# A change to a kernel

A Trainium2 kernel in Tile. Each change is traced through the code before it is run; then its result is given, and at the end why.

## The inputs

From the reference program:

~~~python
D_MODEL = 1024
BATCH = 1
SEQ = 512
DEPTH = 2
CHUNK = 64
N_EVEN = (DEPTH + 1) // 2
N_ODD = DEPTH // 2
EPS = 1e-6
POOL_WIDTH = D_MODEL // 2
POOL_WINDOWS = (2, 4, 8, 16)
POOL_N_GROUPS = len(POOL_WINDOWS)
POOL_GROUP = POOL_WIDTH // POOL_N_GROUPS
ATT_HEAD_DIM = 64
ATT_HEADS = (D_MODEL // 2) // ATT_HEAD_DIM
ATT_WIDTH = ATT_HEADS * ATT_HEAD_DIM
ATT_PREV_CHUNKS = 8
REL_CLIP = 256
MIX_IN = POOL_WIDTH + 3 * ATT_WIDTH
MIX_OUT = POOL_WIDTH + ATT_WIDTH
SSM_EXPAND = 2
SSM_D_INNER = SSM_EXPAND * D_MODEL
SSM_HEAD_DIM = 64
SSM_HEADS = SSM_D_INNER // SSM_HEAD_DIM
SSM_GROUPS = 8
SSM_HEADS_PER_GROUP = SSM_HEADS // SSM_GROUPS
SSM_D_STATE = 128
SSM_D_CONV = 4
SSM_CONV_DIM = SSM_D_INNER + 2 * SSM_GROUPS * SSM_D_STATE
SSM_IN = SSM_D_INNER + SSM_CONV_DIM + SSM_HEADS
DT_MIN = 0.001
DT_MAX = 0.1
MOE_GROUPS = 4
MOE_EXPERTS_PER_GROUP = 8
MOE_EXPERTS = MOE_GROUPS * MOE_EXPERTS_PER_GROUP
MOE_TOP_K = 2
MOE_D_FF = D_MODEL // 8
N_EVEN_2 = (DEPTH + 1) // 2
def setup_inputs(seed=0):
    out = dict(first_inputs(seed))
    for name, value in second_inputs(seed + 1).items():
        if name != "x":
            out[name + "_2"] = value
    return out
def setup_inputs(seed=0):
    import zlib
    import numpy as np
    out = dict(_drawn_inputs(seed))
    spreads = {}
    factors = {'pool_scale': 3.438,
     'rel_bias': 4.537,
     'ssm_conv_b': 5.634,
     'ssm_norm_w': 2.728,
     'moe_b_group': 6.864,
     'moe_b_expert': 6.677,
     'ev_q_norm_2': 8.0,
     'ev_k_norm_2': 8.0,
     'ev_v_norm_2': 3.865,
     'od_a_re_2': 64.0,
     'od_log_dt_2': 18.171,
     'od_b_re_2': 29.136,
     'od_b_im_2': 28.168,
     'od_c_re_2': 29.672,
     'od_c_im_2': 29.168,
     'ffn_conv_b_2': 3.437,
     'od_a_im_2': 6.325}
    for name, (base, spread) in spreads.items():
        noise = np.random.default_rng([zlib.crc32(name.encode()), seed]).standard_normal(out[name].shape)
        drawn = base * np.exp(spread * noise) if base else spread * noise
        out[name] = __import__('jax').numpy.asarray(drawn.astype(out[name].dtype))
    for name, factor in factors.items():
        out[name] = (out[name] * factor).astype(out[name].dtype)
    return out
~~~

## The kernel

This version passes the check below. Parts that the changes do not touch are left out, as marked.

~~~python
import math
from contextlib import ExitStack
import numpy as np
import concourse.bass as bass
import concourse.tile as tile
from concourse import mybir
F32 = mybir.dt.float32
F32R = mybir.dt.float32r
I32 = mybir.dt.int32
AF = mybir.ActivationFunctionType
ALU = mybir.AluOpType
PSUM = bass.MemoryType.PSUM
DRAM = bass.MemoryType.DRAM
ADD, MUL, SUB, MAX, MIN = ALU.add, ALU.mult, ALU.subtract, ALU.max, ALU.min
T = 512
# ... lines 16 to 35 left out
    at = 0
# ... lines 37 to 109 left out
def _build(ctx, tc, A, out, dbg, upto, cap):
    nc = tc.nc
    V, S, G, PE = nc.vector, nc.scalar, nc.gpsimd, nc.tensor
    def pool(stack, name, **kw):
        return stack.enter_context(tc.tile_pool(name=name, bufs=1, reuse_waits="tile", **kw))
# ... lines 115 to 117 left out
    pp = pool(ctx, "psum", space=PSUM)
    dp = pool(ctx, "dram", space=DRAM)
    def tl(p, shape, tag, bufs=1, dt=F32):
        return p.tile(list(shape), dt, name=tag, tag=tag, bufs=bufs)
# ... lines 122 to 124 left out
    def ps_(tag="ps", bufs=3):
        return tl(pp if tag in ("ps", "pm") else phase["px"], [128, T], tag, bufs)
# ... lines 127 to 144 left out
    before = tl(cp, [128, 128], "before")
    V.tensor_scalar(before, jp, 0.0, None, op0=ALU.is_gt)
# ... lines 147 to 158 left out
    same = tl(cp, [128, 128], "same")
    V.tensor_scalar(same, ji, 0.0, None, op0=ALU.is_equal)
# ... lines 161 to 172 left out
    def split(src, hi, lo, scale=None, eng=V):
        if scale is None:
            S.activation(hi, src, AF.Copy)
            eng.tensor_tensor(lo, src, hi.bitcast(F32), op=SUB)
        else:
            S.activation(hi, src, AF.Copy, scale=scale)
# ... lines 179 to 281 left out
    def sumsq(srcs, scale=None):
# ... lines 283 to 292 left out
        for a in accs:
            sts.append(ps_("pm", 2))
# ... lines 295 to 297 left out
    def rstd_of(st, n=1024.0, eps=EPS, w=4, tag="rs"):
# ... lines 299 to 305 left out
    def bcast(y, tag="rb", bufs=1, p_=None, r=None):
        p = ps_("pm", 2)
# ... lines 308 to 313 left out
        S.activation(r, p, AF.Copy)
# ... lines 315 to 328 left out
    def ada(l, seg, eng, ap, p=None, lag=0):
# ... lines 330 to 343 left out
        st = ps_("pm", 2)
# ... lines 345 to 348 left out
    def ada_now(l, seg, p):
# ... lines 350 to 358 left out
        S.activation(rs, r, AF.Copy)
        st = ps_("pm", 2)
# ... lines 361 to 388 left out
    def v_rows(vT, vt, c):
        p = ps_("pm", 2)
# ... lines 391 to 393 left out
    def attend(ap, c, q):
        qT, kT, vt = q["q"], q["k"], q["vt"]
        sm, pts = {}, {}
        def scores(i, h):
            w = 128 * (i + 1)
            pb = 64 * h
            sp = ps_("pa", 2)
            PE.matmul(sp[:, :w], qT[pb:pb + 64, i * 128:w], kT[pb:pb + 64, :w], start=True, stop=True)
# ... lines 402 to 412 left out
        def turned(i, h):
            w = 128 * (i + 1)
            s = sm.pop((i, h))
            tp = ps_("pm", 2)
# ... lines 417 to 419 left out
            S.activation(pt[:, :w], tp[:, :w], AF.Copy)
# ... lines 421 to 438 left out
    def mixer0(rb, mp):
        with ExitStack() as st:
            phase["px"] = pool(st, "px0", space=PSUM)
# ... lines 442 to 453 left out
            pw = tl(ap, [128, 4, 128], "pw")
            nc.sync.dma_start(pw, A["pool_w"])
# ... lines 456 to 458 left out
            def pooled(g):
                ps = ps_()
                PE.matmul(ps, pw[:, g], ys[g], start=True, stop=True)
                mixed[g] = hl(op, 16, ps, C("psc", g))
            for g in range(4):
                w = 2 << g
                u = f_()
                S.activation(u, flow(acts), AF.Copy)
# ... lines 467 to 490 left out
            def inner(c, q):
                def v_of(p):
                    v = q["v"] = f_()
                    S.activation(v, p, AF.Copy)
                def k_of(p):
                    k = q["k"] = tl(ap, [128, T], "k", 2)
                    S.activation(k, p, AF.Copy)
                def q_of(p):
                    a = q["q"] = tl(ap, [128, T], "q", 2)
                    S.activation(a, p, AF.Copy, scale=0.125)
# ... lines 501 to 551 left out
    def ple_proj(l, p, done, after, later):
# ... lines 553 to 559 left out
        for n in range(8):
# ... lines 561 to 565 left out
            S.activation(t, lin(A[f"w_pp{l}"][n], acts), AF.Copy, scale=0.5)
# ... lines 567 to 571 left out
    def moe_begin(l, mp):
# ... lines 573 to 576 left out
        bq = ps_("pm", 2)
# ... lines 578 to 580 left out
        lp = ps_("pm", 2)
        def feed(c):
            h = f_()
            S.activation(h, xs[c], AF.Copy, scale=mod(l, 4, c))
# ... lines 585 to 587 left out
    def moe(l, mp, lp, br):
        with ExitStack() as st:
            phase["px"] = pool(st, f"pxm{l}", space=PSUM)
# ... lines 591 to 600 left out
            for q in range(2):
# ... lines 602 to 605 left out
                S.activation(shift[:, q * 512:(q + 1) * 512], p, AF.Copy)
            rate = rstd_of(sumsq(xs))
            lT = tl(ep, [128, T], "lT")
            ready = S.activation(lT, lp, AF.Copy)
            lq = ps_("pm", 2)
# ... lines 611 to 616 left out
            def row(i):
                for q in range(2):
                    p = ps_("pm" if q else "pa", 2)
# ... lines 620 to 622 left out
                    S.activation(hr[i][:, q * 512:(q + 1) * 512], p, AF.Copy, scale=rate[:, i:i + 1])
# ... lines 624 to 718 left out
            ready = V.tensor_tensor(Qw, io[:, None, 0:8].to_broadcast([128, 8, 8]), tf[:, :, None].to_broadcast([128, 8, 8]),
# ... lines 720 to 732 left out
            qp = ps_("pm", 2)
# ... lines 734 to 748 left out
            def second(w2, hd, v):
                for q in range(2):
# ... lines 751 to 756 left out
                    if q:
                        S.activation(o, pv, AF.Copy)
# ... lines 759 to 762 left out
            def begin(e, ws=None):
# ... lines 764 to 768 left out
                S.activation(hh, win, AF.Copy)
# ... lines 770 to 789 left out
            def turned(hd):
                p = ps_("pm", 2)
                PE.transpose(p[:, 0:128], hd, ident)
                ht = tl(ep, [128, 128], "ht", 2)
                S.activation(ht, p[:, 0:128], AF.Copy)
                return ht
            ws = weights(A["w_ex"][l, 0])
            for t in range(8):
# ... lines 798 to 801 left out
                for q in range(2):
                    p = ps_("pm" if q else "pa", 2)
# ... lines 804 to 806 left out
                    if q:
                        S.activation(o, pv, AF.Copy)
# ... lines 809 to 874 left out
            for q in range(2):
                for t in range(8):
                    p = ps_("pa" if t % 2 else "pm", 2)
# ... lines 878 to 882 left out
                    else:
                        g = half(rows, t)
                        if t % 2:
                            S.activation(g, p, AF.Copy, scale=w)
# ... lines 887 to 897 left out
            st_, m, parts = ps_("pm", 2), 8 if l else 4, []
# ... lines 899 to 961 left out
    def mixer1(mp):
        with ExitStack() as st:
            phase["px"] = pool(st, "px1", space=PSUM)
# ... lines 965 to 975 left out
            tp = ps_("pm", 2)
# ... lines 977 to 987 left out
            cp_ = ps_("pm", 2)
            PE.matmul(cp_[:, :128], upto_m, l1, start=True, stop=True)
            V.tensor_copy(dr[:, :, 1], cp_[:, :128].rearrange("p (i h) -> p i h", i=4))
            tp = ps_("pm", 2)
# ... lines 992 to 999 left out
            def conv(ci, ps):
                c = tl(ap, [128, T], "cv", 7)
                S.activation(c, ps, AF.Identity, scale=hw[:, 3, ci:ci + 1], bias=hw[:, 4, ci:ci + 1])
                for d in (1, 2, 3):
                    V.scalar_tensor_tensor(c[:, d:], ps[:, :T - d], hw[:, 3 - d, ci:ci + 1], c[:, d:], op0=MUL, op1=ADD)
# ... lines 1005 to 1014 left out
            def inner(g):
                q = {}
                for n, ci in enumerate((16 + g, 24 + g, 2 * g, 2 * g + 1)):
                    ps = flow(acts)
                    yield q
                    q["BCXY"[n]] = conv(ci, ps)
            def turn_b(g, q):
                bp = ps_("pm", 2)
# ... lines 1023 to 1026 left out
            def turn_x(g, q):
                xd = q["xd"] = tl(ap, [128, 4, 4, 64], "xd", 1)
                for i in range(4):
                    xp = ps_("pm", 2)
# ... lines 1031 to 1043 left out
            def recur(g, q):
# ... lines 1045 to 1083 left out
                for i in range(4):
# ... lines 1085 to 1087 left out
                    if i < 3:
                        sp = ps_("pm", 2)[:, :256]
# ... lines 1090 to 1122 left out
            def project(g0, n, between=None, last=False):
# ... lines 1124 to 1173 left out
    w_d = tl(dp, [128, 32, 2, 128], "w_d")
# ... lines 1175 to 1177 left out
    def s5_factors(op, ap):
# ... lines 1179 to 1190 left out
            for c in parts:
                V.scalar_tensor_tensor(r, kf, -c, r, op0=MUL, op1=ADD)
        def series(o, z, cs):
            V.tensor_scalar(o, z, cs[-1], cs[-2], op0=MUL, op1=ADD)
            for c in cs[-3::-1]:
                V.tensor_tensor(o, o, z, op=MUL)
                V.tensor_scalar(o, o, c, None, op0=ADD)
        def exp_of(o, z):
            V.tensor_scalar(z, z, -87.0, 88.0, op0=MAX, op1=MIN)
            reduce(z, math.log(2.0), (0.693359375, -2.1219444e-4))
            series(o, z, [1.0 / math.factorial(n) for n in range(11)])
            V.tensor_scalar(ki, kf, 127.0, 8388608.0, op0=ADD, op1=MUL)
            V.tensor_tensor(o, o, ki.bitcast(F32), op=MUL)
        dt = n_("s_dt")
        exp_of(dt, od[:, 2])
        mag, ph = n_("s_mag", p=op), n_("s_ph")
        tt(ph, lr, dt, MUL)
        exp_of(mag, ph)
        tt(ph, li, dt, MUL)
        reduce(ph, math.pi / 2, (1.5703125, 4.8351287841796875e-4, 3.139164786504813e-7))
        sn, cn = n_("s_sn"), n_("s_cn")
        tt(q2, ph, ph, MUL)
        series(sn, q2, [(-1.0) ** n / math.factorial(2 * n + 1) for n in range(8)])
        tt(sn, sn, ph, MUL)
        series(cn, q2, [(-1.0) ** n / math.factorial(2 * n) for n in range(9)])
        V.tensor_scalar(ki, ki, 3, None, op0=ALU.bitwise_and)
        V.tensor_copy(kf, ki)
        ec, es = n_("s_ec"), n_("s_es")
        for e, n in ((ec, 0.0), (es, 1.0)):
            V.tensor_scalar(e, kf, n, None, op0=ALU.is_equal)
            V.tensor_scalar(q, kf, n + 2.0, None, op0=ALU.is_equal)
            tt(e, e, q, SUB)
        pw = n_("s_pw", (128, 32, 9, 2), op)
        uc, us = n_("s_uc", p=op), n_("s_us", p=op)
        tt(uc, cn, ec, MUL)
        tt(q, sn, es, MUL)
        tt(uc, uc, q, SUB)
        tt(us, sn, ec, MUL)
        tt(q, cn, es, MUL)
        tt(us, us, q, ADD)
        ar, ai = n_("s_ar"), n_("s_ai")
        tt(ar, uc, mag, MUL)
        tt(ai, us, mag, MUL)
        den, t = n_("s_den"), n_("s_t")
        tt(den, lr, lr, MUL)
        tt(t, li, li, MUL)
        tt(den, den, t, ADD)
        V.reciprocal(den, den)
        nr, cr, ci = n_("s_nr"), n_("s_cr", p=op), n_("s_ci", p=op)
        V.tensor_scalar(nr, ar, -1.0, None, op0=ADD)
        tt(cr, nr, lr, MUL)
        tt(t, ai, li, MUL)
        tt(cr, cr, t, ADD)
        tt(cr, cr, den, MUL)
        tt(ci, ai, lr, MUL)
        tt(t, nr, li, MUL)
        tt(ci, ci, t, SUB)
        tt(ci, ci, den, MUL)
        V.memset(pw[:, :, 0, 0], 1.0)
        V.memset(pw[:, :, 0, 1], 0.0)
        for m in range(1, 9):
            p0, p1 = pw[:, :, m - 1, 0], pw[:, :, m - 1, 1]
            tt(pw[:, :, m, 0], p0, ar, MUL)
            tt(t, p1, ai, MUL)
            tt(pw[:, :, m, 0], pw[:, :, m, 0], t, SUB)
            tt(pw[:, :, m, 1], p0, ai, MUL)
            tt(t, p1, ar, MUL)
            tt(pw[:, :, m, 1], pw[:, :, m, 1], t, ADD)
        pr = n_("s_pr", (128, 32, 8, 2), op)
        for m in range(8):
            V.tensor_copy(pr[:, :, 7 - m], pw[:, :, m])
        for _ in range(3):
            tt(mag, mag, mag, MUL)
            tt(q, us, us, MUL)
            tt(us, uc, us, MUL)
            tt(us, us, us, ADD)
            tt(uc, uc, uc, MUL)
            tt(uc, uc, q, SUB)
        z = n_("s_z", (128, 112))
        V.memset(z, 0.0)
# ... lines 1271 to 1277 stand in the diff
            gq = slice(4 * q, 4 * q + 4)
            om = tl(ap, [128, 4, 4, 16], "s_om", 2)
            G.dma_start(om, A["od_m"][:, :, gq])
            x = tl(ap, [128, 4, 9, 16], "s_x")
            def cmul(re, im, pr, pi_, mr, mi, x, nmi=None):
                tt(re, pr, mr, MUL)
                tt(x, pi_, mi, MUL)
                tt(re, re, x, SUB)
                tt(im, pr, mi if nmi is None else nmi, MUL)
                tt(x, pi_, mr, MUL)
                tt(im, im, x, ADD if nmi is None else SUB)
            def wide(a, shape):
                return a[:, :, :, None].to_broadcast(shape)
            bf = tl(ap, [128, 144], "s_bb", 2)
            G.memset(bf[:, 128:], 0.0)
            bb = bf[:, 0:128].rearrange("p (a e c) -> p a e c", a=2, e=4)
            xb = tl(ap, [128, 4, 16], "s_xb")
            csh = [128, 4, 16]
            cmul(bb[:, 0], bb[:, 1], cr[:, gq, None].to_broadcast(csh), ci[:, gq, None].to_broadcast(csh),
                 om[:, 0], om[:, 1], xb)
            gsh, vsh = [128, 4, 8, 16], [128, 4, 9, 16]
            gr, gi_ = tl(ap, [128, 4, 16, 8], "s_gr", 2), tl(ap, [128, 4, 16, 8], "s_gi", 2)
            cmul(gr.rearrange("p g c l -> p g l c"), gi_.rearrange("p g c l -> p g l c"), wide(pb[:, gq, :, 0], gsh), wide(pb[:, gq, :, 1], gsh),
                 bb[:, 0, :, None, :].to_broadcast(gsh), bb[:, 1, :, None, :].to_broadcast(gsh), x[:, :, 0:8])
            vr, vi = tl(ap, vsh, "s_vr", 2), tl(ap, vsh, "s_vi", 2)
            G.tensor_scalar(xb, om[:, 3], -1.0, 0.0, op0=MUL, op1=ADD)
            cmul(vr, vi, wide(pw[:, gq, :, 0], vsh), wide(pw[:, gq, :, 1], vsh),
                 om[:, 2, :, None, :].to_broadcast(vsh), om[:, 3, :, None, :].to_broadcast(vsh), x,
                 xb[:, :, None, :].to_broadcast(vsh))
            for a, v in ((0, vr), (1, vi)):
                G.dma_start(v_d[:, gq, a].rearrange("p g (m c) -> p g m c", c=16), v[:, :, 1:9])
            tb = tl(ap, [128, 3, 4, 64], "s_tab")
            xt = x.rearrange("p a b c -> p (a b c)").rearrange("p (a c) -> p a c", a=4)
            G.tensor_copy(tb[:, 0, :, 0], uc[:, gq])
            G.tensor_copy(tb[:, 1, :, 0], us[:, gq])
            for b in range(6):
                n = 1 << b
                sh = [128, 4, n]
                cmul(tb[:, 0, :, n:2 * n], tb[:, 1, :, n:2 * n], tb[:, 0, :, n - 1:n].to_broadcast(sh),
                     tb[:, 1, :, n - 1:n].to_broadcast(sh), tb[:, 0, :, 0:n], tb[:, 1, :, 0:n], xt[:, :, 0:n])
            G.tensor_copy(tb[:, 2], mag[:, gq, None].to_broadcast([128, 4, 64]))
# ... lines 1319 to 1337 stand in the diff
                        PE.matmul(p[32 * e:32 * e + 32, 0:128],
                                  bf[pr, (4 * a + e) * 16:(4 * a + e) * 16 + 32],
                                  m[pr, e, 0:8].rearrange("p m c -> p (m c)"), start=(a == 0), stop=(a == 1))
                S.activation(k[:, ab], p[:, 0:128], AF.Copy)
            for e in range(4):
                g0 = 16 * (q // 2) + 4 * (q % 2) + e
                nc.scalar.dma_start(k_d[g0:g0 + 9:8, :, 112:240].rearrange("g c m -> c g m"), k[32 * e:32 * e + 16])
            yield
    def s5_begin(ap):
        us, U = [], []
        for c in range(8):
            u = tl(ap, [128, 8, 64], f"u{c}")
            V.tensor_scalar(u.rearrange("p t j -> p j t"), xs[c].rearrange("p (j t) -> p j t", t=8), C("nm_1", c), None,
                            op0=MUL)
            nc.sync.dma_start(u_d[8 * c:8 * c + 8].rearrange("g c t j -> (g c) (t j)"), u.rearrange("p t j -> p (t j)"))
            us.append(u)
            if c % 2:
                x = tl(ap, [128, 16, 64], f"U{c // 2}")
                nc.sync.dma_start(x, u_d[8 * c - 8:8 * c + 8].rearrange("g c t j -> (c t) g j"))
                U.append(x)
        return us, U
    def s5_load(wq, q):
        if loaded:
            return loaded.pop(0)
        w = tl(wq, [128, 8, 2, 128], "w5", 4)
        e = nc.sync if q > 1 else G
        e.dma_start(w, w_d[:, 8 * q:8 * q + 8])
        tb = tl(wq, [128, 3, 8, 64], "tab", 2)
        e.dma_start(tb, tab_d[:, :, 8 * q:8 * q + 8])
        return w, tb
    loaded = []
    def mixer3(us, U, wq, hp):
        with ExitStack() as st:
            phase["px"] = pool(st, "px3", space=PSUM)
            ap = pool(st, "mix3")
            bp = pool(st, "s5")
            order = st.enter_context(ExitStack())
            order.enter_context(tc.manual_schedule(engines={mybir.EngineType.PE}))
            acts = []
            y = rstd_of(sumsq(xs))
            yj = tl(ap, [128, 4, 16], "yj")
            V.tensor_tensor(yj, block[:, None, :].to_broadcast([128, 4, 16]), y[:, :, None].to_broadcast([128, 4, 16]), op=MUL)
            rp = ps_("pm", 2)
            PE.matmul(rp[:, 0:64], same, yj.rearrange("p i j -> p (i j)"), start=True, stop=True)
            rj = tl(ap, [128, 64], "rj")
            V.tensor_copy(rj, rp[:, 0:64])
            last = []
            def rates(q):
                with tc.issue_after(last[-1]):
                    for c in (2 * q, 2 * q + 1):
                        G.tensor_tensor(us[c], us[c], rb.rearrange("p (j t) -> p t j", t=8), op=MUL)
            def blocks(q):
                if q:
                    with tc.issue_after(last[-1]) if q > 2 else ExitStack():
                        G.tensor_tensor(U[q], U[q], rj[:, None, :].to_broadcast([128, 16, 64]), op=MUL)
                else:
                    for h in range(2):
                        o = U[q].rearrange("p (b e) j -> p b e j", b=2)[:, :, 4 * h:4 * h + 4]
                        V.tensor_tensor(o, o, rj[:, None, None, :].to_broadcast([128, 2, 4, 64]), op=MUL)
                w, tb = s5_load(wq, q)
                s = []
                for a in range(2):
                    p = ps_("pb", 1) if a and q % 2 else ps_()
                    for e in range(8):
                        for ab in range(2):
                            PE.matmul(p[64 * ab:64 * ab + 64, e * 64:e * 64 + 64], w[:, e, a, 64 * ab:64 * ab + 64],
                                      U[q][:, 8 * ab + e], start=True, stop=True)
                    s.append(p)
                return s, tb
            def states(s, tb, gs=8):
                tr, ti, rr = (tb[:, i].rearrange("p g j -> p (g j)") for i in range(3))
                X = tl(bp, [128, 2, 8, 64], "X", 2)
                V.memset(X[:, :, :, 0:1], 0.0)
                b = [tl(bp, [128, T], f"b{a}", 2) for a in range(2)]
                m = [f_() for a in range(2)]
                for g0 in range(0, 8, gs):
                    c, g = slice(g0 * 64, (g0 + gs) * 64), slice(g0, g0 + gs)
                    for a in range(2):
                        o, n = b[a][:, c], m[a][:, c]
                        V.tensor_tensor(o, s[a][:, c], tr[:, c], op=MUL)
                        V.tensor_tensor(n, s[1 - a][:, c], ti[:, c], op=MUL)
                        V.tensor_tensor(o, o, n, op=SUB if a else ADD)
                        V.tensor_tensor_scan(o, rr[:, c], o, 0.0, op0=MUL, op1=ADD)
                    v = [y.rearrange("p (g j) -> p g j", g=8)[:, g, :63] for y in b + m]
                    for a in range(2):
                        eng = V if a else G
                        eng.tensor_tensor(X[:, a, g, 1:], v[a], tb[:, 0, g, :63], op=MUL)
# ... lines 1425 to 1431 left out
            sides = [slice(64 * ab, 64 * ab + 64) for ab in range(2)]
# ... lines 1433 to 1440 left out
            def outputs(q, tm, v, X):
                o = tl(bp, [128, 8, 8, 16], "o5", 2)
                for e in range(8):
                    if e % 4 == 0:
                        p = ps_("py", 2)
                    for ab in range(2):
                        PE.matmul(p[sides[ab], e % 4 * 128:e % 4 * 128 + 128], U[q][:, 8 * ab + e], tm[:, 8 * ab + e],
                                  start=True, stop=False)
                    for a in range(2):
                        for ab in range(2):
                            PE.matmul(p[sides[ab], e % 4 * 128:e % 4 * 128 + 128], X[sides[ab], a, e],
                                      v[sides[ab], e, a], start=False, stop=(a == 1))
                    if e % 4 == 3:
                        S.activation(o[:, :, e - 3:e + 1].rearrange("p t e c -> p e t c"),
                                     p.rearrange("p (e t c) -> p e t c", e=4, t=8), AF.Copy)
                return o
            def gelus(q, o):
                cs = (2 * q, 2 * q + 1)
                for h in range(2):
                    p = ps_("pm", 2)
                    for t in range(4):
                        PE.transpose(p[:, t * 128:t * 128 + 128], o[:, 4 * h + t].rearrange("p e c -> p (e c)"), ident)
                    for ab, c in enumerate(cs):
                        u = us[c][:, 4 * h:4 * h + 4]
                        V.scalar_tensor_tensor(u, u, C("sd", c), p.rearrange("p (t a j) -> p t a j", t=4, a=2)[:, :, ab],
                                               op0=MUL, op1=ADD)
                for c in cs:
                    y = us[c].rearrange("p t j -> p (t j)")
# ... lines 1469 to 1492 left out
            for n in range(3):
                for a in range(2):
                    early.append(lin(A["w_gl"][8 * a + n][:, :512], acts[:4], last=False,
                                     ps=ps_("pb", 1) if n + a == 3 else ps_("py", 2) if n == 2 or n + a == 2 else None))
# ... lines 1497 to 1504 left out
            ready = iter(early)
            gl = each([A["w_gl"][8 * a + n] for n in range(3, 8) for a in range(2)], acts)
            for n in range(8):
                if n < 3:
                    pa, pb = next(ready), next(ready)
                else:
                    pa, pb = next(gl)[1], next(gl)[1]
                t = f_()
                S.activation(t, pb, AF.Tanh, scale=0.5)
# ... lines 1514 to 1519 left out
    def mixer2(sp, hf):
        with ExitStack() as st:
            phase["px"] = pool(st, "px2", space=PSUM)
# ... lines 1523 to 1543 left out
            def forget():
# ... lines 1545 to 1553 left out
                tp = ps_("pm", 2)
# ... lines 1555 to 1563 left out
                kp = ps_("pm", 2)
# ... lines 1565 to 1572 left out
                tp = ps_("pm", 2)
# ... lines 1574 to 1585 left out
            def inner(c, q):
# ... lines 1587 to 1595 left out
                    q["at"] = V.tensor_tensor(v, p, rb, op=MUL)
# ... lines 1597 to 1600 left out
                st_ = ps_("pm", 2)
# ... lines 1602 to 1607 left out
                S.activation(ye, y[:, :, None].to_broadcast([128, 16, 64]), AF.Copy)
                yield
                yield from vs
            def heads(c, q):
                for a in range(2):
                    p = ps_("pm", 2)
# ... lines 1614 to 1628 left out
                    def bias(i, b=b, bd=bd):
                        r = [(0, 128 * i, b[:, :128 * i])] if i else []
                        return r + [(128 * i, 128 * (i + 1), bd[:, i])]
                    q["bias"].append(bias)
                yield
                att = attend(ap, c, q)
                next(att)
                v_rows(q["v"], vt, c)
                yield
                if c == 0:
                    bcast(r12[:, 0:4], r=rb1)
                for _ in att:
                    yield
                    n, o = divmod(after[0], 2)
                    if n < 8 and o == 0:
                        with tc.issue_after(q["at"].ins):
                            V.scalar_tensor_tensor(xs[n], xs[n], C("fin", n), rb1, op0=MUL, op1=MUL)
                    after[0] += 1
                mixed[4 + c] = hl(hp, 8, q["o"])
            ws = tl(ap, [128, 4, 128], "ws")
            nc.scalar.dma_start(ws, A["w_sp"])
            V.tensor_tensor(ws, ws, upto_m[:, None, :].to_broadcast([128, 4, 128]), op=MUL)
            bs = tl(ap, [128, 4, 128], "bs")
            nc.scalar.dma_start(bs, A["b_sp"].partition_broadcast(128))
            def gated(g, q):
                def gelu_of(n):
                    def then(p):
                        t = q[n] = f_()
                        V.tensor_tensor(t, p, rb, op=MUL)
                        S.activation(t, t, AF.Gelu_apprx_tanh)
                    return then
                yield from flowing(acts, gelu_of("v"))
                us = flowing(acts, gelu_of("u"))
                next(us)
                p = ps_("pm", 2)
                for i in range(4):
                    PE.transpose(p[:, i * 128:(i + 1) * 128], q["v"][:, i * 128:(i + 1) * 128], ident)
                s_ = tl(ap, [128, 4], "gs", 2)
                w = f_()
                for i in range(4):
                    S.activation(w[:, i * 128:(i + 1) * 128], p[:, i * 128:(i + 1) * 128], AF.Square,
                                 accum_out=s_[:, i:i + 1])
                r = rstd_of(s_, 128.0, EPS, 4, "rg")
                vr = q["vr"] = f_()
                V.tensor_tensor(vr.rearrange("p (i c) -> p i c", i=4), p.rearrange("p (i c) -> p i c", i=4),
                                r[:, :, None].to_broadcast([128, 4, 128]), op=MUL)
                yield
                yield from us
            def spatial(g, q):
                yield
                sv = ps_("pa", 2)
                for i in range(4):
                    PE.matmul(sv[:, i * 128:(i + 1) * 128], q["vr"][:, i * 128:(i + 1) * 128], ws[:, g], start=True, stop=True)
                y = tl(ap, [128, T], "gy", 2)
                V.scalar_tensor_tensor(y.rearrange("p (i t) -> p i t", i=4), sv.rearrange("p (i t) -> p i t", i=4),
                                       C("vg", g), bs[:, g:g + 1].to_broadcast([128, 4, 128]), op0=MUL, op1=ADD)
                V.tensor_tensor(y, y, q["u"], op=MUL)
                mixed[g] = hl(hp, 8, y)
                yield
            late = [forget()]
            for c in range(8):
                q = {"vt": vt}
                for _ in inner(c, q) if c < 4 else gated(c - 4, q):
                    for t in late:
                        step(t)
                late.append(heads(c, q) if c < 4 else spatial(c - 4, q))
            drain(chain(*late))
            dump("xf", xs)
            s5f = s5_factors(sp, ap)
            for n in range(8):
                p = flow(mixed[4:] + mixed[:4])
                V.tensor_tensor(xs[n], xs[n], p, op=ADD)
                outs.append(hl(hf, 8, xs[n], C("nf_0", n)))
                renewed(n)
            order.close()
        dump("b2m0", xs)
        return s5f, outs
    def ffn(l, op, hf, acts, s5f=None):
        after = []
        with ExitStack() as st:
# ... lines 1709 to 1715 stand in the diff
                for j in range(11 * half, 11 * half + 11):
                    hc = []
                    for a in range(2):
                        n = 22 * a + j
                        t = f_()
                        V.tensor_tensor(t, next(up)[1], rb, op=MUL)
                        c = tl(ap, [128, T], "hc", 3)
                        S.activation(c, t, AF.Identity, scale=C(f"fw{l}2", n), bias=C(f"fb{l}", n))
                        for d in (1, 2):
                            V.scalar_tensor_tensor(c[:, d:], t[:, :T - d], C(f"fw{l}{2 - d}", n), c[:, d:],
                                                   op0=MUL, op1=ADD)
                        hc.append(c)
                    S.activation(hc[0], hc[0], AF.Silu)
                    V.tensor_tensor(hc[0], hc[0], hc[1], op=MUL)
                    act.append(hl(op, 14, hc[0]))
                    if j % 3 == 0:
                        step(sg)
                    if j % 3 == 2 or j == 21:
                        step(sg)
                for n, p in each([A[f"w_fd{l}"][n][:, 1408 * half:1408 * half + 1408] for n in range(8)], act):
                    V.tensor_tensor(xs[n], xs[n], p, op=ADD)
                    if half:
                        after.append(hl(hf, 8, xs[n]))
                        renewed(n)
            drain(sg)
        dump(f"b2f{l}", xs)
        return after
    def ple(l, acts):
        with ExitStack() as st:
            hp = pool(st, f"hp{l}")
            pr = [tl(hp, [128, T], f"pp{n}") for n in range(8)]
            for n in range(8):
                nc.sync.dma_start(pr[n], pp_d[l, n])
            ahead((A[f"w_pg{l}"][0], 1024))
            rb = bcast(rstd_of(sumsq(xs)))
            def join(n, p, cs=slice(0, T)):
                t = f_()[:, cs]
                V.tensor_tensor(t, p, rb[:, cs], op=MUL)
                S.activation(t, t, AF.Tanh, scale=0.5)
                V.scalar_tensor_tensor(t, t, 1.0, pr[n][:, cs], op0=ADD, op1=MUL)
                V.tensor_tensor(xs[n][:, cs], xs[n][:, cs], t, op=ADD)
                if not l:
                    renewed(n, cs)
            for n, p in each([A[f"w_pg{l}"][n] for n in range(7)], acts):
                join(n, p)
            for cs, p in in_halves(A[f"w_pg{l}"][7], acts):
                join(7, p, cs)
        dump(f"b2p{l}", xs)
    with ExitStack() as b1:
        with ExitStack() as st:
            p = pool(st, "ada")
            rb = bcast(rstd_of(sumsq(xs)))
            ada_now(0, 1, p)
            ada_now(0, 0, p)
        with ExitStack() as st:
            mp = pool(st, "moew")
            early = mixer0(rb, mp)
            if upto == "xm0":
                return
            moe(0, mp, *early)
            if upto == "x0":
                return
        with ExitStack() as st:
            mp = pool(st, "moew1")
            early = mixer1(mp)
            if upto == "xm1":
                return
            moe(1, mp, *early)
        if upto == "x1":
            return
    with ExitStack() as b2:
        hf = pool(b2, "hf")
        with ExitStack() as st:
            s5f, acts = mixer2(pool(st, "s5par"), hf)
            if upto == "b2m0":
                return
            acts = ffn(0, pool(st, "of0"), hf, acts, s5f)
        if upto == "b2f0":
            return
        with ExitStack() as st:
# ... lines 1796 to 1825 left out
~~~

## The check

Each version is built for the chip and then run in the instruction-level simulator with its race detector on. The run must end, and the outputs must be finite and agree with the reference within bounds. A version can fail by a data race, a semaphore race, a deadlock, NaN or inf, wrong values, a read of memory that it has not written, or a refusal by the build. The simulator fills memory that was never written with NaN and refuses most reads of bytes that still belong to an earlier tile. Tile gives a tile its slot at its first write; tiles of one tag take their slots in the order in which the code first writes them, while other ready work may be reordered; a deadlock over slots is found when the kernel is built. The race detector takes semaphore waits and drains, with what follows from them, as order. Queue order serves between TensorE's matmuls and transposes, except in the row-tile case below; on another engine it does not order a compute instruction's write after an earlier compute instruction's read, whatever the distance. It also counts as data races, when nothing orders them, two engines on one PSUM bank and 32-partition quadrant, reads included; two matmuls from different row tiles of one tiling mode into one bank and quadrant; and two Pool instructions in which different Q7 cores both read or both write the same 16 partitions, the cores being counted from each operand's start partition. A wait on an engine's compute instruction covers its earlier compute instructions. Most reads of SBUF or PSUM bytes last written under another tensor's name are refused, padding included.

## Change 1, to the kernel above

~~~diff
--- before.py
+++ after.py
@@ -1271,7 +1271,7 @@
         for c in range(8):
             nc.scalar.dma_start(k_d.rearrange("g c m -> (g c) m")[c * 128:(c + 1) * 128, 0:112], z)
         return pw, pr, uc, us, mag, cr, ci
-    def s5_setup(ap, pw, pb, uc, us, mag, cr, ci):
+    def s5_setup(ap, px, pw, pb, uc, us, mag, cr, ci):
         def tt(o, a, b, op):
             G.tensor_tensor(o, a, b, op=op)
         for q in range(8):
@@ -1319,19 +1319,18 @@
             G.memset(tb[:, 2, :, 0:1], 0.0)
             G.dma_start(tab_d[:, :, gq], tb)
             yield
+            w = tl(ap, [128, 4, 2, 128], "s_w", 1)
             for h in range(2):
                 p = ps_("pm", 2)
                 for g in range(2):
                     for a, m in ((0, gr), (1, gi_)):
                         PE.transpose(p[:, (2 * g + a) * 128:(2 * g + a + 1) * 128],
                                      m[:, 2 * h + g].rearrange("p c l -> p (c l)"), ident)
-                w = tl(ap, [128, 2, 2, 128], "s_w", 1)
-                S.activation(w.rearrange("p g a m -> p (g a m)"), p, AF.Copy)
-                g0 = 4 * q + 2 * h
-                nc.scalar.dma_start(w_d[:, g0:g0 + 2], w)
+                S.activation(w[:, 2 * h:2 * h + 2].rearrange("p g a m -> p (g a m)"), p, AF.Copy)
+            nc.scalar.dma_start(w_d[:, gq], w)
             k = tl(ap, [128, 2, 128], "s_k", 1)
             for ab in range(2):
-                p = ps_("pm", 2)
+                p = tl(px, [128, T], "sk", 2)
                 pr = slice(64 * ab, 64 * ab + 64)
                 for a, m in ((0, vr), (1, vi)):
                     for e in range(4):
@@ -1709,7 +1708,7 @@
             ap = pool(st, f"ff{l}")
             ahead((A[f"w_fu{l}"][0], 1024))
             rb = bcast(rstd_of(sumsq(xs)))
-            sg = s5_setup(pool(st, "s5set"), *s5f) if l == 0 else iter(())
+            sg = s5_setup(pool(st, "s5set"), pool(st, "pxs", space=PSUM), *s5f) if l == 0 else iter(())
             for half in range(2):
                 act = []
                 up = each([A[f"w_fu{l}"][22 * a + j] for j in range(11 * half, 11 * half + 11) for a in range(2)], acts)
~~~

### Trace

1. The diff, hunk by hunk.
- Hunk 1: `s5_setup` gains a parameter `px`.
- Hunk 2a: the SBUF tile of tag `s_w` moves out of the `h` loop, grows from `[128, 2, 2, 128]` to `[128, 4, 2, 128]`, still bufs 1. Two ScalarE copies fill `w[:, 0:2]` and `w[:, 2:4]`; one DMA `w_d[:, gq]` replaces two.
- Hunk 2b: the PSUM tile of the `k` matmuls leaves tag `pm` (pool `pp`, 2 slots) for new tag `sk` in `px`, `[128, 512]` fp32, 2 slots.
- Hunk 3: `ffn` opens a PSUM pool `pxs` for `l == 0` and passes it as `px`.

2. Arguments. `s5_factors` returns `pw, pr, uc, us, mag, cr, ci`, seven values; the signature after `ap, px` has `pw, pb, uc, us, mag, cr, ci`, also seven. The call passes the SBUF pool first, the PSUM pool second. The positions match.

3. Coverage of `w`. `p` holds 512 columns, written by transposes at `(2 * g + a) * 128` = 0, 128, 256, 384. The destination `w[:, 2 * h:2 * h + 2]` is 2 × 2 × 128 = 512 contiguous fp32 per partition. For h = 0 it is bytes 0 to 2047, from `m[:, 0]`, `m[:, 1]`; for h = 1 bytes 2048 to 4095, from `m[:, 2]`, `m[:, 3]`. Does the DMA read an unwritten byte? The two copies cover all 4096 bytes on 128 partitions under the name `s_w` before `nc.scalar.dma_start(w_d[:, gq], w)`, which depends on both.

4. Indices of `w_d`, shape `[128, 32, 2, 128]`. Old: `g0 = 4 * q + 2 * h`, two groups each. New: `gq = slice(4 * q, 4 * q + 4)`. q = 0 writes groups 0 to 3, q = 1 groups 4 to 7, q = 4 groups 16 to 19, q = 7 groups 28 to 31. Local group 2h + g lands on 4q + 2h + g in both versions. `s5_load` reads `w_d[:, 8 * q:8 * q + 8]`, the same bytes as before. The transfer is fp32 to fp32, 4 KiB contiguous per partition, with no cast and no PSUM side.

5. The single slot of `s_w`. Trip q + 1's first copy needs the slot, which frees when trip q's DMA has read it. That DMA waits on trip q's two copies, both earlier in program order, and those wait on `pm` tiles whose transposes need `gr`, `gi_`. No `yield` stands between the allocation and the DMA, so no `ffn` work is traced while `w` is half filled. The chain runs backwards in program order only, so it forms no cycle. The removed per-`h` DMA takes along one wait, second copy after first DMA, which guarded bytes the second copy no longer touches. SBUF grows by 2 KiB per partition; the total cannot be formed from the printed lines.

6. PSUM space. The Trainium skill, "PSUM — Partial Sum Buffer", gives 8 banks of 2 KiB; a `[128, 512]` fp32 tile is one bank. `pp` holds `ps` 3 + `pm` 2 = 5 banks. `pxs` adds 2: 7. Is a phase pool open beside it? `px2` closes with the stack of `mixer2`; the printed lines of `ffn` open no other PSUM pool. Cross-check: `mixer3` holds 5 + `pb` 1 + `py` 2 = 8, and `pxs` closes with the stack of `ffn` before then. The bodies of `each`, `bcast`, `renewed` are partly left out. Seven banks fit.

7. Contents of an `sk` tile. For each `ab` the matmuls write `p[32 * e:32 * e + 32, 0:128]` for e = 0 to 3, so all 128 partitions, columns 0 to 127. The four a = 0 matmuls carry `start`, each clearing bits only on its own quadrant; the four a = 1 matmuls add. `S.activation(k[:, ab], p[:, 0:128], AF.Copy)` reads exactly the written columns. Stale bits left by `px2` in those banks are cleared by `start=(a == 0)`. Values are unchanged.

8. Row tiles within one trip. Operands `bf[pr, ...]` and `m[pr, e, 0:8]` start at partition 0 for ab = 0 and 64 for ab = 1: two row tiles of one mode, K = 64, M = 32. The Trainium skill, "PSUM — Partial Sum Buffer", warns that different row tiles may not use one bank at once and that software must synchronise them. Within trip q, are both tiles in different banks? Queue order does not finish one before the other, so the slots matter. Tile n of tag `sk` is (q, ab) with n = 2q + ab. Tile 0 takes slot A. Tile 1 takes B, or A after tile 0's release; the release follows the ScalarE copy, which waited on the ab = 0 matmuls. Either way the pair is separated, by bank or by a semaphore chain PE → ScalarE → PE.

9. Row tiles across trips. Tile 2 (q = 1, ab = 0) reuses a slot held by tile 0 or tile 1; tile 8 and tile 9 (q = 4), and tiles 14, 15 (q = 7), do likewise. The pool is made with `reuse_waits="tile"`, and every previous holder's last access is the ScalarE copy into `k`. The first matmul into a reused slot must wait for that read, and that read waited for the holder's last matmul. A wait on an engine's compute instruction covers its earlier compute instructions, so all eight earlier writes are ordered before the new ones even if the slot changes row tile. The same wait keeps PE and ScalarE off one bank together.

10. Slot deadlock on `sk`. The copy of tile n needs `k` (tag `s_k`, one slot), freed by the four `k_d` DMAs of the previous trip, which need that trip's copies. Nothing there waits on a later tile, so two slots suffice.

11. What leaves tag `pm`. Per trip it had four `s5_setup` tiles, now two, each written by full transposes and read by ScalarE. Did the removed tiles carry an order that is still needed? The `k` matmuls depend on `bf`, `vr`, `vi` by data; the transposes on `gr`, `gi_`. Those reads are tracked per tile. Each `pm` reuse still waits on its own holder's reader.

12. First use of the `pxs` banks. They lie in the three banks `px2` freed. Their last readers are VectorE operations such as the `scalar_tensor_tensor` on `sv`; a new pool's tile is placed after those releases, and the first `sk` write also follows the transposes' position in `ffn`, whose inputs depend on the updated `xs`. Later, `px3` takes the banks after the copies into `k`, on which the `k_d` data depends.

13. Weighing. Coverage, indices, bank count and accumulation flags close on printed lines. The riskiest new access is the row-tile matmul into a reused `sk` bank; it is closed by `S.activation(k[:, ab], p[:, 0:128], AF.Copy)`, which stands between successive holders. The remaining exposure is 2 KiB more SBUF in a total that cannot be summed. The version should pass.

Verdict before the run: it passes the check (chance of passing: 84 in 100).

### Result

The version passed the check. It also gave the right result on a Trainium2 chip.

## Why change 1 passed

A near version failed with a data race:

~~~text
PsumBankConflict: PSUM bank conflict (core 0): PE WRITE(sk_15876) and the earlier PE WRITE(sk_15876) both use PSUM bank 7, partitions 0-31, and nothing orders them: the earlier instruction is PE instruction #6971 and engine PE is only synchronized with PE instructions through #6910. PSUM collision: two Tensor Engine matmuls from different row tiles (stationary operands at SBUF partitions 0 and 64, tiling mode 64x32) write the same PSUM bank quadrant (partitions 0-31 and 0-31) without ordering. The PE array runs different row tiles of one tiling mode concurrently; on trn2 this is NRT error 1004 (PSUM_COLLISION) at 4 or more fp32 columns per matmul and silently wrong sums at 1-2 columns.
[cut]
~~~

From that version to this one:

~~~diff
--- before.py
+++ after.py
@@ -1322,5 +1322,5 @@
             w = tl(ap, [128, 4, 2, 128], "s_w", 1)
             for h in range(2):
-                p = tl(px, [128, T], "sw", 2)
+                p = ps_("pm", 2)
                 for g in range(2):
                     for a, m in ((0, gr), (1, gi_)):
@@ -1330,13 +1330,13 @@
             nc.scalar.dma_start(w_d[:, gq], w)
             k = tl(ap, [128, 2, 128], "s_k", 1)
-            p = tl(px, [128, T], "sk", 1)
             for ab in range(2):
+                p = tl(px, [128, T], "sk", 2)
                 pr = slice(64 * ab, 64 * ab + 64)
                 for a, m in ((0, vr), (1, vi)):
                     for e in range(4):
-                        PE.matmul(p[32 * e:32 * e + 32, 128 * ab:128 * ab + 128],
+                        PE.matmul(p[32 * e:32 * e + 32, 0:128],
                                   bf[pr, (4 * a + e) * 16:(4 * a + e) * 16 + 32],
                                   m[pr, e, 0:8].rearrange("p m c -> p (m c)"), start=(a == 0), stop=(a == 1))
-            S.activation(k.rearrange("p a m -> p (a m)"), p[:, 0:256], AF.Copy)
+                S.activation(k[:, ab], p[:, 0:128], AF.Copy)
             for e in range(4):
                 g0 = 16 * (q // 2) + 4 * (q % 2) + e
~~~

The place most exposed is the group of `k` matmuls. Their operands `bf[pr, ...]` and `m[pr, e, 0:8]` start at partition 0 for `ab` = 0 and at 64 for `ab` = 1, so they are two row tiles, and both write all four quadrants through `p[32 * e:32 * e + 32, ...]`. The Trainium skill, "PSUM — Partial Sum Buffer", states the deciding rule: different row tiles may not use one bank at once, and software must synchronise them. The message says the same.

The near version allocated `tl(px, [128, T], "sk", 1)` once, outside the `ab` loop, and separated the row tiles only by columns, `128 * ab:128 * ab + 128`. One tile is one bank, and its single ScalarE copy came after all 16 matmuls, so only queue order lay between them. The message names that pair: two PE writes to `sk_15876`, bank 7, partitions 0-31, stationary operands at 0 and 64, which is `e` = 0 of each `ab`.

This version keeps `p = tl(px, [128, T], "sk", 2)` inside the loop, so each row tile owns its tile. A reused slot waits for `S.activation(k[:, ab], p[:, 0:128], AF.Copy)`, which waited for the earlier matmuls. The old `ps_("pm", 2)` stood at the same place and gave the same protection.

The trace in hindsight. The forecast was right. Steps 8 and 9 decided it: one tile per row tile, and the ScalarE copy between successive holders of a slot.

One clause of step 12 gives no order: the transposes and the `k` matmuls of `s5_setup` read `gr`, `gi_`, `bf`, `vr` and `vi`, which are computed from `od_m` and the results of `s5_factors`, not from the updated `xs`.

Step 5 left the SBUF total unsummed, and step 6 counted 7 banks with helper bodies left out; the build accepted both, which settles the space. Step 12 rested on a guess about how a new pool's banks are ordered after the freed `px2` banks; the race detector found nothing there.

To carry over. When a change moves or merges the PSUM tile of matmuls whose operands start at different partitions (here 0 and 64) and which write the same quadrant in one tiling mode, check that each row tile still gets its own tile, or that a semaphore wait or an explicit drain lies between them. Different columns of one bank and quadrant do not separate them.
